# A change to a kernel

A Trainium2 kernel in raw Bass for eight cores. Each change is traced through the code before it is run; then its result is given, and at the end why.

## The inputs

From the reference program:

~~~python
D_MODEL = 1024
BATCH = 1
SEQ = 1024
DEPTH = 1
HEAD_DIM = 64
SWA_Q_HEADS = 8
SWA_KV_HEADS = 2
SWA_GROUP = SWA_Q_HEADS // SWA_KV_HEADS
WINDOW = 128
BLOCK = 128
FOX_HEADS = 8
ROPE_THETA = 10000.0
SWA_Q_W = SWA_Q_HEADS * HEAD_DIM
SWA_KV_W = SWA_KV_HEADS * HEAD_DIM
FOX_W = FOX_HEADS * HEAD_DIM
MIX_WIDTH = SWA_Q_W + FOX_W
IN_PROJ_W = SWA_Q_W + 2 * SWA_KV_W + 3 * FOX_W + FOX_HEADS
PEER_HEADS = 8
PEER_N_KEYS = 128
PEER_N_EXPERTS = PEER_N_KEYS ** 2
PEER_QUERY_DIM = 256
PEER_HALF = PEER_QUERY_DIM // 2
PEER_TOPK = 16
PEER_CHUNK = 128
PLE_DIM = 256
RMS_EPS = 1e-6
kernel_name = "hymba_swa_fox_peer_layer"
_drawn_inputs = setup_inputs
def setup_inputs(seed: int = 0) -> dict:
    key = jax.random.key(seed)
    ks = jax.random.split(key, 20)
    f32 = jnp.float32
    D = D_MODEL
    def nrm(k, shape, scale):
        return jax.random.normal(k, shape, f32) * scale
    def gain(k, shape):
        return 1.0 + 0.02 * jax.random.normal(k, shape, f32)
    return {
        "x": jax.random.normal(ks[0], (BATCH, SEQ, D), f32),
        "p": jax.random.normal(ks[1], (DEPTH, BATCH, SEQ, PLE_DIM), f32),
        "norm_mix_g": gain(ks[2], (DEPTH, D)),
        "w_in": nrm(ks[3], (DEPTH, D, IN_PROJ_W), D ** -0.5),
        "b_forget": jax.random.uniform(ks[4], (DEPTH, FOX_HEADS), f32, 1.0, 4.0),
        "sinks": nrm(ks[5], (DEPTH, SWA_Q_HEADS), 0.5),
        "g_out_a": gain(ks[6], (DEPTH, SWA_Q_W)),
        "g_out_b": gain(ks[7], (DEPTH, FOX_W)),
        "w_out": nrm(ks[8], (DEPTH, MIX_WIDTH, D), MIX_WIDTH ** -0.5),
        "norm_ffn_g": gain(ks[9], (DEPTH, D)),
        "w_query": nrm(ks[10], (DEPTH, D, PEER_HEADS * PEER_QUERY_DIM), D ** -0.5),
        "sub_keys": nrm(ks[11], (DEPTH, 2, PEER_N_KEYS, PEER_HALF), PEER_HALF ** -0.5),
        "expert_u": nrm(ks[12], (DEPTH, PEER_N_EXPERTS, D), D ** -0.5),
        "expert_v": nrm(ks[13], (DEPTH, PEER_N_EXPERTS, D), PEER_HEADS ** -0.5),
        "norm_ple_g": gain(ks[14], (DEPTH, D)),
        "w_ple_gate": nrm(ks[15], (DEPTH, D, D), D ** -0.5),
        "w_ple_proj": nrm(ks[16], (DEPTH, PLE_DIM, D), PLE_DIM ** -0.5),
        "norm_final_g": gain(ks[17], (D,)),
    }
def setup_inputs(seed=0):
    import zlib
    import numpy as np
    out = dict(_drawn_inputs(seed))
    spreads = {}
    factors = {'sinks': 7.428,
     'g_out_a': 10.719,
     'g_out_b': 11.135,
     'norm_ffn_g': 10.625,
     'norm_ple_g': 64.0,
     'norm_final_g': 8.299}
    for name, (base, spread) in spreads.items():
        noise = np.random.default_rng([zlib.crc32(name.encode()), seed]).standard_normal(out[name].shape)
        drawn = base * np.exp(spread * noise) if base else spread * noise
        out[name] = __import__('jax').numpy.asarray(drawn.astype(out[name].dtype))
    for name, factor in factors.items():
        out[name] = (out[name] * factor).astype(out[name].dtype)
    return out
~~~

## The kernel

This version passes the check below. Parts that the changes do not touch are left out, as marked.

~~~python
from contextlib import ExitStack
import numpy as np
import concourse.bass as bass
from concourse import mybir
F32 = mybir.dt.float32
F32R = mybir.dt.float32r
BF16 = mybir.dt.bfloat16
U32 = mybir.dt.uint32
ACT = mybir.ActivationFunctionType
ALU = mybir.AluOpType
AX = mybir.AxisListType
NCORES = 8
P = 128
T = 1024
NB = T // P
# ... lines 16 to 18 left out
HALF = 512
HEAD = 64
SWA_HEADS, SWA_KV, FOX_HEADS = 8, 2, 8
PAIRS = 4
# ... lines 23 to 29 left out
PEER_HEADS, KEYS, TOPK = 8, 128, 16
SEL = PEER_HEADS * TOPK
# ... lines 32 to 34 left out
LOWEST = -3.4e38
SCALE = HEAD ** -0.5
def spread(ap, at, n):
    shape = list(ap.shape)
    return ap.unsqueeze(at).broadcast_to(shape[:at] + [n] + shape[at:])
def joined(ap):
    return ap.rearrange("p a b -> p (a b)")
class Tools:
    def __init__(self, nc):
        self.nc, self.held = nc, []
    def sem(self, name):
        self.held.append(self.nc.alloc_semaphore(name=name))
        return self.held[-1]
    def sems(self, name, n):
        return [self.sem(f"{name}{s}") for s in range(n)]
    def recycle(self):
        self.nc.clear_and_free_semaphores(self.held)
        self.nc.all_engine_barrier()
        self.held = []
    def sb(self, ctx, name, shape, dt=F32, side="left"):
        return ctx.enter_context(self.nc.sbuf_tensor(name, shape, dt, side=side))
    def ps(self, ctx, name, shape, dt=F32):
        return ctx.enter_context(self.nc.psum_tensor(name, shape, dt))
class Chain:
# ... lines 59 to 66 stand in the diff
    pe.matmul(out, lhs_hi, rhs_lo, start=False, stop=False)
    return pe.matmul(out, lhs_lo, rhs_hi, start=False, stop=last)
class Pieces:
    VALUES, QUERIES, KEYS = range(0, DC), range(DC, 2 * DC), range(2 * DC, 2 * DC + PAIRS)
    N = KEYS.stop
    RAW, SLOTS = 5, 3
    def __init__(self, tl, first, ctx, d):
        self.d = d
        self.hi = tl.sb(ctx, "piece_hi", [P, self.SLOTS, D], F32R, "right")
        self.lo = tl.sb(ctx, "piece_lo", [P, self.SLOTS, D], F32R, "right")
        self.gain = tl.sb(ctx, "piece_gain", [P, DC], F32, "right")
        self.gain_loaded = tl.sem("piece_gain_loaded")
        self.loaded = first.sems("piece_loaded", self.N - 1) + [tl.sem("piece_last_loaded")]
# ... lines 80 to 113 left out
    def gain_keys(self, pool, p):
        pool.wait_ge(self.loaded[p], 16)
        rows = self.held(p).rearrange("p (k f) -> p k f", k=DC)
        pool.tensor_tensor(rows, rows, spread(self.gain[:], 2, P), ALU.mult).then_inc(self.gained, 1)
    def split_hi(self, act, p):
# ... lines 119 to 121 left out
        if p in self.KEYS:
            act.wait_ge(self.gained, p - self.KEYS.start + 1)
            act.copy(self.parts(p)[0], self.held(p)).then_inc(self.hi_ready, 1)
        else:
            act.mul(self.parts(p)[0], self.held(p), self.row_gain(p)).then_inc(self.hi_ready, 1)
    def split_lo(self, engine, p):
        hi, lo = self.parts(p)
        engine.wait_ge(self.hi_ready, p + 1)
        if p in self.KEYS:
            q = engine.tensor_tensor(lo, self.held(p), hi.bitcast(F32), ALU.subtract)
        else:
            q = engine.scalar_tensor_tensor(out=lo, in0=self.held(p), scalar=self.row_gain(p), in1=hi.bitcast(F32),
                                            op0=ALU.mult, op1=ALU.subtract)
        q.then_inc(self.last_lo_ready if p == self.N - 1 else self.lo_ready, 1)
def keep_fox_values(dve, v, rstd, t, product):
    return dve.tensor_scalar(v[:, t, V_FOX:V_KEEP].rearrange("p (n w) -> p n w", n=2),
                             product[:, V_FOX:2 * HALF - V_FOX].rearrange("p (n w) -> p n w", n=2)[:, :, 0:V_PART],
                             rstd[:, t:t + 1], None, ALU.mult)
def values_and_queries(nc, tl, d, const, banks, h, v, swa_k, queries, xt_hi, xt_lo, rstd, pieces):
# ... lines 141 to 143 left out
    PARTS = [slice(n * DC // 2, (n + 1) * DC // 2) for n in range(2)]
# ... lines 145 to 149 left out
    with ExitStack() as ctx:
# ... lines 151 to 169 left out
        rstd_ready = tl.sem("mix_rstd_ready")
# ... lines 171 to 177 left out
        def cols(i):
            return slice(ORDER[i] * P, (ORDER[i] + 1) * P)
# ... lines 180 to 230 left out
        def _(act):
            def hi(i):
                act.wait_ge(xt_loaded[i], 16)
                act.copy(xt_hi[:, :, cols(i)], xt_in[:, i % XT]).then_inc(hi_ready, 1)
            def hi_part(i, part):
                act.wait_ge(xt_part_loaded[part * len(TOGETHER) + i], 16)
                act.copy(xt_hi[:, PARTS[part], cols(i)], xt_in[:, i, PARTS[part]]).then_inc(hi_ready, 1)
            def stats(i):
# ... lines 239 to 242 left out
                act.activation(square[:, i % 2, :], source(i), ACT.Square,
                               accum_out=ssq[:, t:t + 1]).then_inc(squared, 1)
                act.wait_ge(squared, i + 1)
                act.activation(root[:, t:t + 1], ssq[:, t:t + 1], ACT.Sqrt, scale=1.0 / D,
# ... lines 247 to 276 left out
            for p in pieces.KEYS[:pieces.SLOTS]:
                pieces.split_hi(act, p)
        @block.vector
        def _(dve):
# ... lines 281 to 288 left out
            def invert(i):
                t = ORDER[i]
                dve.wait_ge(rooted, i + 1)
                dve.reciprocal(rstd[:, t:t + 1], root[:, t:t + 1]).then_inc(rstd_ready, 1)
            def keep(i):
                o = out[turn_of(i) % OUTS]
                t = ORDER[i]
                dve.wait_ge(rstd_ready, i + 1)
                dve.wait_ge(out_ready, i + 1)
                if t >= PREV:
                    dve.tensor_scalar(v[:, t, 0:V_FOX], o[:, 0, 0:V_FOX], rstd[:, t:t + 1], None, ALU.mult)
                    dve.tensor_scalar(swa_k[:, t - PREV, :], o[:, 1, V_PART:V_PART + P], rstd[:, t:t + 1], None, ALU.mult)
                keep_fox_values(dve, v, rstd, t, joined(o)).then_inc(out_read, 1)
# ... lines 302 to 332 left out
            dve.tensor_scalar(queries[:], joined(out[Q_TURN % OUTS]), rstd[:, OWN:OWN + 1], None, ALU.mult) \
                .then_inc(out_read, 1)
            split(pieces.KEYS[:pieces.SLOTS])
            keep(NB - 2)
        @block.gpsimd
        def _(pool):
# ... lines 339 to 341 left out
            for p in pieces.KEYS[:pieces.SLOTS]:
                pieces.gain_keys(pool, p)
        @block.tensor
        def _(pe):
# ... lines 346 to 363 left out
            def own_queries():
                bank_free(Q_TURN)
                for k in range(DC):
                    pieces.wait_split(pe, DC + k)
                    w = pieces.parts(DC + k)
                    for n in range(2):
                        now = slice(n * HALF, (n + 1) * HALF)
                        q = three_passes(pe, out[Q_TURN % OUTS][:, n, :], xt_hi[:, k, cols(0)], xt_lo[:, k, cols(0)],
                                         w[0][:, now], w[1][:, now], k == 0, k == DC - 1)
# ... lines 373 to 383 left out
def keys_and_decay(nc, tl, ctx, d, const, banks, xt_hi, xt_lo, rstd, v, swa_k, queries, pieces, att, scratch):
# ... lines 385 to 397 left out
    z, z_neg, neg_abs, e, soft, low, log_f, after = (
        tl.sb(ctx, f"kd_{n}", [P, NB, FOX_HEADS])
        for n in ("z", "z_neg", "neg_abs", "e", "soft", "low", "log_f", "after"))
# ... lines 401 to 416 left out
    step = tl.sem("kd_step")
# ... lines 418 to 438 left out
    def halves(u):
        return slice(u * HEAD, (u + 1) * HEAD)
# ... lines 441 to 455 left out
    def keep_head_hi(act, c, u):
        act.copy(att["fox_k"][2 * c + u][halves(u), :], keys_f32[halves(u), :]).then_inc(hi_read, 1)
# ... lines 458 to 476 left out
        for rows, n, part in ((att["key_rows"], 0, key_hi), (att["key_rows"], 1, key_lo),
                              (query_rows, 2, query_hi), (query_rows, 3, query_lo)):
# ... lines 479 to 481 left out
    def scalar(act):
# ... lines 483 to 494 left out
        act.copy(rstd_row[:, 0:HALF], turned[:, 0].rearrange("p c t -> p (c t)")).then_inc(row_ready, 1)
# ... lines 496 to 498 left out
        act.copy(token_sums[:], total[:, 0, 0:NB * FOX_HEADS]).then_inc(sums_kept, 1)
        act.wait_ge(turned_ready, 1)
        for kind in (FOX, SWA):
            for u in range(2):
                for to in range(2):
                    q = act.mul(heads_of(kind, "hi", u, to), turned[halves(u), kind, :, :], SCALE)
# ... lines 505 to 507 left out
    def gpsimd(pool):
        pool.memset(head_pick[:], 0.0).then_inc(pick_cleared, 1)
        pool.wait_ge(rstd_split, 1)
        for part, of in ((rstd_diag_hi, rstd_hi), (rstd_diag_lo, rstd_lo)):
            pool.tensor_tensor(part[:], spread(const["ident"][:], 1, NB), spread(of[:].bitcast(F32), 2, P), ALU.mult) \
# ... lines 513 to 520 left out
        pool.tensor_tensor(att["fox_rows"][:], spread(query_rows[:].bitcast(F32), 1, FOX_HEADS),
                           spread(head_pick[:], 2, P), ALU.mult).then_inc(masked, 1)
    def vector(dve):
        chain = Chain(dve, step)
        def scale(c):
# ... lines 526 to 528 left out
            dve.tensor_tensor(keys_f32[:], joined(out[c % 2][:]), rstd_row[:], ALU.mult) \
                .then_inc(scaled_ready, 1)
        def rotate(x, heads, block_of, to):
# ... lines 532 to 534 left out
            for s in range(2):
                now = slice(s * HEAD // 2, (s + 1) * HEAD // 2)
                dve.tensor_tensor(part[:, :, s, :], view[:, :, 1 - s, :], spread(sin[:, block_of, now], 1, heads),
                                  ALU.mult)
            chain.step(dve.tensor_tensor(straight[:, to, 0:n].rearrange("p (g f) -> p g f", g=heads),
                                         x.rearrange("p (g f) -> p g f", g=heads),
                                         spread(cos[:, block_of, :], 1, heads), ALU.mult))
            dve.tensor_tensor(x, straight[:, to, 0:n], partner[:, to, 0:n], ALU.add).then_inc(rotated, 1)
        keep_fox_values(dve, v, rstd, VALUES_ORDER[-1], joined(banks["turned"][:]))
        chain.step(dve.tensor_copy(rstd_hi[:], rstd[:]))
        dve.tensor_tensor(rstd_lo[:], rstd[:], rstd_hi[:].bitcast(F32), ALU.subtract).then_inc(rstd_split, 1)
        dve.tensor_copy(att["ident16"][:], const["ident"][:])
        dve.wait_ge(small_loaded, 16 * N_SMALL)
        chain.step(dve.tensor_tensor(z[:], v[:, :, V_FORGET:V_KEEP], spread(bias[:], 1, NB), ALU.add))
        dve.tensor_scalar(low[:], z[:], 0.0, None, ALU.min)
        chain.step(dve.tensor_scalar(z_neg[:], z[:], -1.0, None, ALU.mult))
# ... lines 551 to 553 left out
        chain.step(dve.tensor_tensor(log_f[:], low[:], soft[:], ALU.subtract))
        chain.step(dve.memset(after[:, OWN, :], 0.0))
        for t in reversed(range(OWN)):
            w = dve.tensor_tensor(after[:, t, :], after[:, t + 1, :], log_f[:, t + 1, :], ALU.add)
            if t:
                chain.step(w)
# ... lines 560 to 563 left out
        scale(0)
# ... lines 565 to 568 left out
        dve.tensor_scalar(att["neg_sinks"][:], att["sinks"][:], -1.0, None, ALU.mult)
        scale(1)
        dve.wait_ge(summed, 1)
        chain.step(dve.tensor_tensor(sums[:], joined(total[0:FOX_HEADS, :, :]), key_mask[:], ALU.add))
        chain.step(dve.tensor_copy(key_hi[:], sums[:]))
        chain.step(dve.tensor_tensor(key_lo[:], sums[:], key_hi[:].bitcast(F32), ALU.subtract))
        own = slice(OWN * P, T)
        dve.tensor_scalar(query_hi[:], key_hi[:, own].bitcast(F32), -1.0, None, ALU.mult)
        dve.tensor_scalar(query_lo[:], key_lo[:, own].bitcast(F32), -1.0, None, ALU.mult).then_inc(parts_ready, 1)
        dve.wait_ge(turned_ready, 1)
        for kind in (FOX, SWA):
            dve.wait_ge(q_hi_ready, (FOX, SWA).index(kind) + 1)
            for u in range(2):
                for to in range(2):
                    q = dve.scalar_tensor_tensor(out=heads_of(kind, "lo", u, to), in0=turned[halves(u), kind, :, :],
                                                 scalar=SCALE, in1=heads_of(kind, "hi", u, u).bitcast(F32),
                                                 op0=ALU.mult, op1=ALU.subtract)
        q.then_inc(q_ready, 1)
        keep_lo(dve, 1)
        scale(2)
# ... lines 589 to 597 left out
        scale(3)
    def tensor(pe):
        def keys(c):
            p = pieces.KEYS[c]
            w = pieces.parts(p)
            pieces.wait_split(pe, p)
            if c >= 2:
                pe.wait_ge(scaled_ready, c - 1)
            for n in range(2):
                now = slice(n * HALF, (n + 1) * HALF)
                for k in range(DC):
                    rows = slice(k * P, (k + 1) * P)
                    q = three_passes(pe, out[c % 2][:, n, :], w[0][:, rows], w[1][:, rows],
                                     xt_hi[:, k, now], xt_lo[:, k, now], k == 0, k == DC - 1)
            q.then_inc(pieces.used, 1)
        keys(0)
# ... lines 614 to 621 left out
        keys(1)
        pe.wait_ge(logs_ready, 1)
        in_block = total[:, 0, 0:NB * FOX_HEADS]
        pe.matmul(in_block, later[:], joined(log_f[:]), start=True, stop=False)
        pe.matmul(in_block, ones[:].bitcast(F32), joined(after[:]), start=False, stop=True).then_inc(token_summed, 1)
# ... lines 627 to 636 left out
        keys(2)
# ... lines 638 to 642 left out
        keys(3)
    sems = {"small_loaded": (small_loaded, 16 * N_SMALL), "keys": lo_read, "scaled": scaled_ready, "masked": masked,
# ... lines 645 to 648 left out
def attention(nc, tl, ctx, const, v, att, ready, keep_last, keys_used, banks, mixed, h, w, loaded, norms, ahead):
# ... lines 650 to 679 left out
    act_t, halves = norms["act_t"], [slice(n * HALF, (n + 1) * HALF) for n in range(2)]
    product_of = (banks["wide"], banks["y"])
    OUT = 0
# ... lines 683 to 690 left out
    def vector(dve):
        def maximum(u, c):
# ... lines 693 to 695 left out
            if u in FOX:
                dve.tensor_reduce(neg_max[:, u:u + 1], joined(fox_s[u][:]), AX.X, ALU.max,
                                  negate=True).then_inc(max_ready[u], 1)
                return
            dve.tensor_reduce(neg_cap[:], swa_s[:], AX.X, ALU.max, negate=True).then_inc(capped, 1)
# ... lines 701 to 711 left out
        def take(u, c):
# ... lines 713 to 718 left out
            dve.tensor_tensor(total[:], row_sum[:, 2:4], sink_e[:], ALU.add).then_inc(totalled, 1)
# ... lines 720 to 726 left out
        for c in range(PAIRS):
# ... lines 728 to 738 left out
            dve.tensor_tensor(mixed[:, fox_at:fox_at + 2 * HEAD].rearrange("p (h d) -> p h d", d=HEAD),
                              o[:, 0:2, :], spread(inv[:, 0:2], 2, HEAD), ALU.mult)
            swa = mixed[:, 0:SWA_HEADS * HEAD].rearrange("p (u c d) -> p u c d", u=2, d=HEAD)
            dve.tensor_tensor(swa[:, :, c, :], o[:, 2:4, :], spread(inv[:, 2:4], 2, HEAD),
                              ALU.mult).then_inc(o_read, 1)
        dve.wait_ge(loaded["row_gains"], 16)
        dve.wait_ge(mixed_turned, 2)
        for i, k in enumerate(LATE[2:]):
            q = dve.tensor_scalar(act_t[:, k, :], turned_at(len(EARLY) + 2 + i), w["row_gains"][:, OUT, k:k + 1], None,
                                  ALU.mult)
        q.then_inc(act_t_ready[1], 1)
        dve.wait_ge(norms["rooted"], 1)
        dve.reciprocal(norms["rstd"][:, OUT, 0:2], norms["root"][:, OUT, 0:2]).then_inc(norms["rstd_ready"], 1)
        dve.wait_ge(norms["rstd_ready"], 1)
        for n in range(2):
            for g in range(2):
                dve.wait_ge(norms["wide_ready"], 2 * n + g + 1)
                q = dve.scalar_tensor_tensor(out=h[:, halves[n]], in0=product_of[g][:, n, :],
                                             scalar=norms["rstd"][:, OUT, g:g + 1], in1=h[:, halves[n]],
                                             op0=ALU.mult, op1=ALU.add)
# ... lines 759 to 762 left out
    def scalar(act):
        for c in range(PAIRS):
            for u in FOX:
# ... lines 766 to 769 left out
                act.activation(fox_p[:, u, :], joined(fox_s[u][:]), ACT.Exp, bias=neg_max[:, u:u + 1],
                               accum_out=row_sum[:, u:u + 1]).then_inc(prob[u], 1)
# ... lines 772 to 780 left out
            for g in range(2):
                q = act.activation(swa_p[:, g, :], swa_s[:, g, :], ACT.Exp,
                                   bias=neg_max[:, 2 + g:3 + g], accum_out=row_sum[:, 2 + g:3 + g])
            q.then_inc(prob[SWA], 1)
        act.wait_ge(loaded["row_gains"], 16)
        for part, chunks in enumerate((EARLY, LATE[:2])):
            act.wait_ge(mixed_turned, part + 1)
            for i, k in enumerate(chunks):
                q = act.mul(act_t[:, k, :], turned_at(len(EARLY) * part + i), w["row_gains"][:, OUT, k:k + 1])
# ... lines 790 to 793 left out
        for n in range(2):
            act.activation(norms["square"][:, n, :], mixed[:, halves[n]], ACT.Square,
                           accum_out=norms["ssq"][:, OUT, n:n + 1]).then_inc(norms["squared"], 1)
        act.wait_ge(norms["squared"], 2)
        act.activation(norms["root"][:, OUT, 0:2], norms["ssq"][:, OUT, 0:2], ACT.Sqrt, scale=1.0 / HALF,
                       bias=const["eps"][:, 0:1]).then_inc(norms["rooted"], 1)
    def tensor(pe):
        def score(u, c):
# ... lines 802 to 814 left out
            pe.wait_ge(ready["keys"], 2 * c + u + 1)
            for n in range(2):
                now = slice(n * HALF, (n + 1) * HALF)
                out = fox_s[u][:, n, :]
                for part in ("fox_q_hi", "fox_q_lo"):
                    pe.matmul(out, att[part][:, head, :], att["fox_k"][head][:, now],
# ... lines 821 to 824 left out
                q = pe.matmul(out, att["fox_rows"][:, head, :], att["key_rows"][:, now], start=False, stop=True)
# ... lines 826 to 910 left out
def rest(nc, tl, ctx, d, const, h, banks, norms, mixed, ple, w, loaded, stored, out_dram):
    GROUP = 8
    GROUPS = SEL // GROUP
    DIAGS = GROUP
    U_HOME, U_LATER, V_HOME = GROUP, GROUP, PEER_HEADS
    U_RING = U_HOME + U_LATER
    U_SHRINKS = SEL - 2 * TOPK
    GATE_SPLIT = [range(DC // 2), range(DC // 2, DC)]
    GATE_LO_AFTER = (3, GROUP + 3)
    SPLIT = range(SEL - GROUP, SEL)
    WHOLE = range(SPLIT.start)
    ident, eps = const["ident"], const["eps"]
    square, ssq, mean, root, rstd, act_t = (norms[n] for n in ("square", "ssq", "mean", "root", "rstd", "act_t"))
    squared, rooted, rstd_ready, wide_ready, projected, h_ready, h_step = (
        norms[n] for n in ("squared", "rooted", "rstd_ready", "wide_ready", "projected", "h_ready", "h_step"))
# ... lines 926 to 930 left out
    scores = tl.sb(choosing, "scores", [P, PEER_HEADS, 2, KEYS])
# ... lines 932 to 935 left out
    best = tl.sb(ctx, "best", [P, PEER_HEADS, TOPK])
# ... lines 937 to 941 left out
    iota = tl.sb(ctx, "iota", [P, TOPK])
    top_v = tl.sb(ctx, "top_v", [P, 2, TOPK])
    top_p = tl.sb(ctx, "top_p", [P, 2, TOPK], U32)
    left = tl.sb(ctx, "left", [P, 2, KEYS])
    pair_sum = tl.sb(ctx, "pair_sum", [P, TOPK, TOPK])
    pair_left = tl.sb(ctx, "pair_left", [P, TOPK * TOPK])
    neg_best = tl.sb(ctx, "neg_best", [P, PEER_HEADS])
    place = tl.sb(ctx, "place", [P, TOPK], U32)
    digit_u = tl.sb(ctx, "digit_u", [P, 2, TOPK], U32)
    pick = tl.sb(ctx, "pick", [P, 2, TOPK, TOPK])
    key = tl.sb(ctx, "key", [P, 2, TOPK])
    expert = tl.sb(ctx, "expert", [P, SEL], U32)
    expert_half = tl.sb(ctx, "expert_half", [P, 2, TOPK], U32)
    gate_e = tl.sb(ctx, "gate_e", [P, PEER_HEADS, TOPK])
    gate_sum = tl.sb(ctx, "gate_sum", [P, PEER_HEADS])
    gate_inv = tl.sb(ctx, "gate_inv", [P, PEER_HEADS])
# ... lines 958 to 963 left out
    u_slots = [*(u_home[:, n, :] for n in range(U_HOME)), *(u_later[:, n, :] for n in range(U_LATER))]
    v_spare = tl.sb(ctx, "v_spare", [P, 2, D])
    v_slots = [*(v_spare[:, n, :] for n in range(2)), scaled[:], w["gain_ffn"][:], *(v_home[:, n, :] for n in range(V_HOME)),
               *(w["ple_proj"][:, n, :] for n in range(2)), joined(act_t[:]), mixed[:]]
    V_RING = len(v_slots)
    V_EARLY = 4
    LAG, LAG_EARLY = V_RING, V_RING + GROUP
    CATCH_UP = range(SEL // 2, SEL // 2 + 2 * GROUP)
    def v_issued(j):
        if j >= CATCH_UP.stop:
            return j - LAG + 1
# ... lines 975 to 981 stand in the diff
        return (j // U_RING if j < U_SHRINKS else U_SHRINKS // U_RING + (j - U_SHRINKS) // U_LATER) + 1
    def v_row(j, cols=slice(0, D)):
        return v_slots[j % V_RING][:, cols]
    product = tl.sb(ctx, "product", [P, 2, D], BF16)
    dot = tl.sb(ctx, "dot", [P, SEL])
    gelu = tl.sb(ctx, "gelu", [P, SEL])
    coef = tl.sb(ctx, "coef", [P, SEL])
# ... lines 989 to 994 stand in the diff
    OUT_COLS = [GATE_COLS[0], slice(GATE_COLS[0].stop, D)]
    gained = mixed[:, OUT_COLS[0]]
    gate_out = [wide[:, 0, 0:3 * P], wide[:, 1, 0:3 * P], s_bank[0][:, 0:2 * P]]
    iota_loaded = tl.sem("iota_loaded")
    ple_out = tl.sem("ple_out")
    ple_ready = tl.sem("ple_ready")
    mean_ready = tl.sem("mean_ready")
    scaled_ready = tl.sems("scaled_ready", 2)
    turned_ready = norms["turned_ready"]
    act_t_ready = tl.sems("act_t_ready", 2)
    q_ready = tl.sem("q_ready")
    query_ready = tl.sem("query_ready")
# ... lines 1007 to 1012 stand in the diff
    gate_inv_ready = tl.sem("gate_inv_ready")
    gate_ready = tl.sem("gate_ready")
    u_loaded = tl.sems("u_loaded", U_RING)
    v_loaded = tl.sems("v_loaded", V_RING)
    v_half_loaded = tl.sems("v_half_loaded", len(SPLIT))
    dotted = tl.sem("dotted")
    gelu_ready = tl.sem("gelu_ready")
    coef_ready = tl.sem("coef_ready")
    diag_ready = tl.sem("diag_ready")
    summed = tl.sem("summed")
# ... lines 1023 to 1031 left out
    OUT, FFN, PLE_NORM, LAST = range(4)
    halves = [slice(n * HALF, (n + 1) * HALF) for n in range(2)]
    SCORE_AFTER = {1: (0, 1), **{i: (i - 1,) for i in range(3, 2 * PEER_HEADS)}}
    SCORE_AFTER[2 * PEER_HEADS - 1] = (2 * PEER_HEADS - 2, 2 * PEER_HEADS - 1)
    def sync(sp):
        sp.dma_start(w["gate"][:], d["w_ple_gate"].rearrange("(k p) d -> p k d", p=P)).then_inc(loaded["ple_gate"], 16)
        def load_query(c):
            sp.dma_start(w["query"][1][:, c], d["w_query"][PEER_HEADS + c]).then_inc(loaded["query"][2 + c // 4], 16)
# ... lines 1040 to 1044 left out
        for c in range(PEER_HEADS):
            if c not in projected_first:
                load_query(c)
        for n in range(2):
            sp.wait_ge(scaled_ready[n], 1)
            sp.dma_start(out_dram[:, OUT_COLS[n]], scaled[:, OUT_COLS[n]]).then_inc(stored, 16)
        sp.wait_ge(stored, 32)
    def gpsimd(pool):
        def gather(rows, table, index, arrived):
            pool.indirect_dma_start(out=rows, out_offset=None, in_=table,
                                    in_offset=bass.IndirectOffsetOnAxis(ap=index, axis=0)).then_inc(arrived, 16)
# ... lines 1056 to 1062 stand in the diff
            if j >= U_RING:
                pool.wait_ge(dotted, j - (U_RING if j < U_SHRINKS else U_LATER) + 1)
            gather(u_slots[u_slot(j)], d["expert_u"][:, :], expert[:, j:j + 1], u_loaded[u_slot(j)])
        def v_whole(i):
            if i == V_EARLY - 1:
                pool.wait_ge(xn_ready, 1)
            if i == V_EARLY:
                pool.wait_ge(q_ready, 2 * PEER_HEADS)
                pool.wait_ge(ple_out, 1)
            if i >= V_RING:
                pool.wait_ge(summed, i - V_RING + 1)
            gather(v_row(i), v_table, expert[:, i:i + 1], v_loaded[i % V_RING])
        def v_half(j, n):
            if n == 0:
                pool.wait_ge(summed, j - V_RING + 1)
            at = j % TOPK
# ... lines 1079 to 1084 left out
        for i in range(SEL - LAG, WHOLE.stop):
            v_whole(i)
        pool.wait_ge(experts_ready, 2 * PEER_HEADS + 1)
# ... lines 1088 to 1091 left out
        pool.tensor_tensor(gained, h[:, OUT_COLS[0]], w["gain_final"][:, OUT_COLS[0]], ALU.mult) \
            .then_inc(gained_ready, 1)
    def scalar(act):
        done = [2]
        def squares(norm, n, src, cols):
            if done[0] >= 2:
                act.wait_ge(squared, done[0] - 1)
            act.activation(square[:, done[0] % 2, 0:cols.stop - cols.start], src[:, cols], ACT.Square,
                           accum_out=ssq[:, norm, n:n + 1]).then_inc(squared, 1)
            done[0] += 1
        def roots(norm):
            act.wait_ge(mean_ready, norm)
            act.activation(root[:, norm, 0:1], mean[:, norm:norm + 1], ACT.Sqrt, scale=1.0 / D,
                           bias=eps[:, 0:1]).then_inc(rooted, 1)
        def take_turned(i):
            act.wait_ge(turned_ready, 2 * (i - 1) + 1)
            for k in range(DC // 2):
                act.mul(act_t[:, k, :], turned[:, k, :], w["row_gains"][:, i, k:k + 1]).then_inc(act_t_ready[0], 1)
        for n in range(2):
            act.wait_ge(h_ready, n + 1)
            squares(FFN, n, h, halves[n])
            if n == 0:
                take_turned(1)
        roots(FFN)
        for i in range(2 * PEER_HEADS):
            act.wait_ge(q_ready, i + 1)
            if i >= 2:
# ... lines 1119 to 1131 stand in the diff
            act.activation(gelu[:, at], dot[:, at], ACT.Gelu).then_inc(gelu_ready, 1)
        def diagonals(g):
            act.wait_ge(coef_ready, g + 1)
            for j in range(g * GROUP, (g + 1) * GROUP):
                if j >= DIAGS:
                    act.wait_ge(summed, j - DIAGS + 1)
                act.mul(diag[:, j % DIAGS, :], ident[:], coef[:, j:j + 1]).then_inc(diag_ready, 1)
        def gate_weights_hi(k):
            act.mul(w["gate_hi"][:, k, :], w["gate"][:, k, :], w["row_gains"][:, 2, k:k + 1]).then_inc(gate_hi_ready, 1)
        gate_exp(0)
        gate_exp(1)
        for i in range(PEER_HEADS):
            activate(2 * i)
            if i == 0:
                act.wait_ge(ple_out, 1)
                act.copy(ple[:], joined(wide[:])).then_inc(ple_ready, 1)
            if i == PEER_HEADS - 1:
# ... lines 1149 to 1152 left out
            if i == PEER_HEADS - 2:
# ... lines 1154 to 1157 left out
            if i + 2 < PEER_HEADS:
                gate_exp(i + 2)
            diagonals(2 * i + 1)
            if i == PEER_HEADS - 2:
# ... lines 1162 to 1164 left out
        for n in range(2):
            now = slice(n * DC // 2, (n + 1) * DC // 2)
            act.wait_ge(turned_ready, 2 + n + 1)
            act.copy(act_hi[:, now, :], turned[:, now, :]).then_inc(act_hi_ready, 1)
# ... lines 1169 to 1172 left out
        act.wait_ge(rstd_ready, PLE_NORM + 1)
        def sigmoid(n):
            act.wait_ge(wide_ready, 4 + n + 1)
            act.activation(xn[:, GATE_COLS[n]], gate_out[n], ACT.Sigmoid,
                           scale=rstd[:, PLE_NORM, 0:1]).then_inc(sig_ready, 1)
# ... lines 1178 to 1183 left out
        roots(LAST)
        act.wait_ge(gained_ready, 1)
        act.wait_ge(rstd_ready, LAST + 1)
        act.mul(scaled[:, OUT_COLS[0]], gained, rstd[:, LAST, 0:1]).then_inc(scaled_ready[0], 1)
    def vector(dve):
        chain = Chain(dve, step)
        def invert(norm, groups):
            dve.wait_ge(rooted, norm + 1)
            dve.reciprocal(rstd[:, norm, 0:groups], root[:, norm, 0:groups]).then_inc(rstd_ready, 1)
            dve.wait_ge(rstd_ready, norm + 1)
        def whole_norm(norm, parts=2):
# ... lines 1195 to 1243 stand in the diff
                q = dve.tensor_scalar(expert_half[:, n, :], expert[:, SEL - TOPK:SEL], 2.0, float(n), ALU.mult, ALU.add)
            q.then_inc(experts_ready, 1)
        def gates(i):
            dve.wait_ge(gate_e_ready, i + 1)
            dve.reciprocal(gate_inv[:, i:i + 1], gate_sum[:, i:i + 1]).then_inc(gate_inv_ready, 1)
            dve.wait_ge(gate_inv_ready, i + 1)
            dve.tensor_scalar(gate[:, i * TOPK:(i + 1) * TOPK], gate_e[:, i, :], gate_inv[:, i:i + 1], None,
                              ALU.mult).then_inc(gate_ready, 1)
        def coefs(g):
            at = slice(g * GROUP, (g + 1) * GROUP)
            dve.wait_ge(gelu_ready, g + 1)
            dve.wait_ge(gate_ready, g * GROUP // TOPK + 1)
            dve.tensor_tensor(coef[:, at], gelu[:, at], gate[:, at], ALU.mult).then_inc(coef_ready, 1)
        def gate_weights_lo(k):
            dve.wait_ge(gate_hi_ready, k + 1)
            dve.scalar_tensor_tensor(out=w["gate_lo"][:, k, :], in0=w["gate"][:, k, :],
                                     scalar=w["row_gains"][:, 2, k:k + 1], in1=w["gate_hi"][:, k, :].bitcast(F32),
                                     op0=ALU.mult, op1=ALU.subtract).then_inc(gate_lo_ready, 1)
        def take_turned(i):
            dve.wait_ge(turned_ready, 2 * (i - 1) + 2)
            dve.tensor_tensor(act_t[:, DC // 2:DC, :], turned[:, DC // 2:DC, :],
                              spread(w["row_gains"][:, i, DC // 2:DC], 2, P), ALU.mult).then_inc(act_t_ready[1], 1)
        take_turned(1)
        whole_norm(FFN)
        dve.wait_ge(loaded["gains"], 32)
        dve.wait_ge(h_ready, 2)
# ... lines 1270 to 1276 stand in the diff
                j = i * TOPK + k
                dve.wait_ge(u_loaded[u_slot(j)], 16 * u_uses(j))
                if j >= 2:
                    dve.wait_ge(dotted, j - 1)
# ... lines 1281 to 1296 stand in the diff
            coefs(2 * i)
        coefs(GROUPS - 1)
        def split_lo(n):
            now = slice(n * DC // 2, (n + 1) * DC // 2)
            dve.wait_ge(act_hi_ready, n + 1)
            dve.tensor_tensor(act_lo[:, now, :], turned[:, now, :], act_hi[:, now, :].bitcast(F32),
                              ALU.subtract).then_inc(act_lo_ready, 1)
        dve.wait_ge(coef_ready, GROUPS)
        h_chain = Chain(dve, h_step)
        h_chain.n = 2
        def add_row(j, n):
            return dve.scalar_tensor_tensor(out=h[:, halves[n]], in0=v_row(j, halves[n]), scalar=coef[:, j:j + 1],
                                            in1=h[:, halves[n]], op0=ALU.mult, op1=ALU.add)
        def add_sum(n):
            return dve.tensor_tensor(h[:, halves[n]], h[:, halves[n]], y[:, n, :], ALU.add)
        for n, j in enumerate(SPLIT):
            if n == SUMS_AT:
                dve.wait_ge(summed, WHOLE.stop)
                add_sum(1)
                h_chain.step(add_sum(0))
            dve.wait_ge(v_loaded[j % V_RING], 16 * (j // V_RING + 1))
            if j < SPLIT[-1]:
                h_chain.step(add_row(j, 0))
            else:
                add_row(j, 0).then_inc(h_ready, 1)
        for n, j in enumerate(SPLIT):
            dve.wait_ge(v_half_loaded[n], 16)
            if j < SPLIT[-1]:
                h_chain.step(add_row(j, 1))
# ... lines 1326 to 1332 left out
        for n, cols in enumerate(GATE_COLS):
            dve.wait_ge(sig_ready, n + 1)
            dve.tensor_tensor(ple[:, cols], ple[:, cols], xn[:, cols], ALU.mult).then_inc(part_ready, 1)
            dve.wait_ge(part_ready, n + 1)
            dve.tensor_tensor(h[:, cols], h[:, cols], ple[:, cols], ALU.add).then_inc(h_ready, 1)
        dve.wait_ge(h_ready, 4 + len(GATE_COLS))
        dve.scalar_tensor_tensor(out=product[:, 0, cols], in0=h[:, cols], scalar=1.0, in1=h[:, cols], op0=ALU.mult,
                                 op1=ALU.mult, accum_out=ssq[:, LAST, 2:3]).then_inc(last_squared, 1)
        dve.wait_ge(last_squared, 1)
        whole_norm(LAST, len(GATE_COLS))
        dve.scalar_tensor_tensor(out=scaled[:, OUT_COLS[1]], in0=h[:, OUT_COLS[1]], scalar=rstd[:, LAST, 0:1],
                                 in1=w["gain_final"][:, OUT_COLS[1]], op0=ALU.mult,
                                 op1=ALU.mult).then_inc(scaled_ready[1], 1)
    def tensor(pe):
# ... lines 1347 to 1350 left out
        def query_product(i, ks):
            pe.wait_ge(loaded["query"][i // 4], 16 if i < PEER_HEADS else 64)
            for k in ks:
                q = pe.matmul(q_out[i % 2], w["query"][i // PEER_HEADS][:, i % PEER_HEADS, k, :], act_t[:, k, :],
# ... lines 1355 to 1357 left out
        first, second = range(DC // 2), range(DC // 2, DC)
        for k in first:
# ... lines 1360 to 1362 left out
        turn(1, h)
        query_product(1, first)
        pe.wait_ge(act_t_ready[1], 1)
        for i in range(2):
            query_product(i, second)
        pe.wait_ge(loaded["keys"], 16)
        for i in range(1, 2 * PEER_HEADS):
            if i >= 2:
                pe.wait_ge(query_ready, i - 1)
                query_product(i, range(DC))
            for j in SCORE_AFTER.get(i, ()):
# ... lines 1374 to 1379 stand in the diff
        for n in range(2):
            for k in range(PLE // P):
                q = pe.matmul(wide[:, n, :], w["p_t"][:, k, :], w["ple_proj"][:, k, halves[n]],
                              start=(k == 0), stop=(k == PLE // P - 1))
        q.then_inc(ple_out, 1)
        for j in WHOLE:
            pe.wait_ge(diag_ready, j + 1)
            pe.wait_ge(v_loaded[j % V_RING], 16 * (j // V_RING + 1))
            for n in range(2):
                q = pe.matmul(y[:, n, :], diag[:, j % DIAGS, :], v_row(j, halves[n]), start=(j == 0),
                              stop=(j == WHOLE[-1]))
# ... lines 1391 to 1408 left out
        for g in range(len(GATE_COLS)):
            by_hi(g, first)
        pe.wait_ge(act_lo_ready, 1)
        for g in range(len(GATE_COLS)):
            by_lo(g, first)
# ... lines 1414 to 1447 left out
def program(nc, d, out):
    with ExitStack() as top:
        tl = Tools(nc)
# ... lines 1451 to 1454 left out
        loaded = {n: nc.alloc_semaphore(name=f"{n}_loaded")
                  for n in ("row_gains", "gains", "ple", "out", "keys", "ple_gate")}
# ... lines 1457 to 1467 left out
        first = Tools(nc)
        pieces = Pieces(tl, first, acts, d)
        rstd = tl.sb(att_ctx, "rstd_mix", [P, NB])
        values_and_queries(nc, first, d, const, banks, h, v, swa_k, queries, xt_hi, xt_lo, rstd, pieces)
        first.recycle()
# ... lines 1473 to 1499 left out
        keys, ready, keep_last = keys_and_decay(nc, tl, keys_ctx, d, const, banks, xt_hi, xt_lo, rstd, v, swa_k, queries,
# ... lines 1501 to 1510 left out
        w["keys"] = tl.sb(late, "sub_keys", [P, 2, KEYS], F32, "right")
        norms = {n: tl.sb(late, n, shape, dt, "right") for n, shape, dt in (
            ("act_t", [P, DC, P], F32), ("square", [P, 2, HALF], BF16), ("ssq", [P, 4, 3], F32), ("mean", [P, 4], F32),
            ("root", [P, 4, 2], F32), ("rstd", [P, 4, 2], F32))}
        query_a = tl.sb(late, "w_query", [P, PEER_HEADS, DC, P], F32, "right")
        query_b = tl.sb(late, "w_out_then_query", [P, PEER_HEADS, DC, P], F32, "right")
# ... lines 1517 to 1519 left out
        norms.update({n: tl.sem(n) for n in ("squared", "rooted", "rstd_ready", "wide_ready", "projected", "turned_ready",
                                             "h_ready", "h_step")})
        attend = attention(
            nc, tl, att_ctx, const, v, att, ready, keep_last, (pieces.used, DC + PAIRS), banks, mixed, h, w, loaded, norms,
            [(w["row_gains"][:], d["row_gains"][:, :, :], loaded["row_gains"]),
             (w["out"], d["w_out"].rearrange("(k p) d -> p k d", p=P), loaded["out"]),
             *((w[g][:], d[g].partition_broadcast(P), loaded["gains"]) for g in ("gain_ffn", "gain_final")),
             (w["keys"][:], d["sub_keys"].rearrange("c p k -> p c k"), loaded["keys"]),
# ... lines 1528 to 1532 left out
        in_turn(nc, keys, attend, rest(nc, tl, late, d, const, h, banks, norms, mixed, ple, w, loaded, stored, out))
# ... lines 1534 to 1570 left out
def constants():
    row = np.arange(ROWS)
    return {
        "ident": np.eye(P, dtype=np.float32),
        "iota": np.arange(TOPK, dtype=np.float32),
# ... lines 1576 to 1585 left out
    before = np.where((k > q) & (core > 0), 0.0, NEG)
# ... lines 1587 to 1593 left out
def kernel(**inputs):
# ... lines 1595 to 1600 left out
    for core in range(NCORES):
        order = [(core + 1 + t) % NB for t in range(NB)]
        own = slice(core * P, (core + 1) * P)
# ... lines 1604 to 1614 left out
~~~

## The check

Each version is built for the chip and then run in the instruction-level simulator with its race detector on. The run must end, and the outputs must be finite and agree with the reference within bounds. A version can fail by a data race, a semaphore race, a deadlock, NaN or inf, wrong values, a read of memory that it has not written, or a refusal by the build. The simulator fills memory that was never written with NaN and refuses most reads of bytes that still belong to an earlier tile.

## Change 1, to the kernel above

~~~diff
--- before.py
+++ after.py
@@ -59,8 +59,12 @@
     def __init__(self, engine, sem):
         self.engine, self.sem, self.n = engine, sem, 0
     def step(self, instruction):
+        self.mark(instruction)
+        self.marked()
+    def mark(self, instruction):
         self.n += 1
         instruction.then_inc(self.sem, 1)
+    def marked(self):
         self.engine.wait_ge(self.sem, self.n)
 def three_passes(pe, out, lhs_hi, lhs_lo, rhs_hi, rhs_lo, first=True, last=True):
     pe.matmul(out, lhs_hi, rhs_hi, start=first, stop=False)
@@ -975,7 +979,7 @@
         if j in CATCH_UP:
             n = j - CATCH_UP.start + 1
             return CATCH_UP.start - LAG_EARLY + n + n // 2
-        return max(j - LAG_EARLY + 1, min(j - LAG + 1, V_EARLY), 0)
+        return max(j - LAG_EARLY + 1, min(j - LAG + 1, V_EARLY), int(j >= 0))
     def u_slot(j):
         return j % U_RING if j < U_SHRINKS else U_HOME + j % U_LATER
     def u_uses(j):
@@ -989,6 +993,7 @@
     q_out = [x[:, 0, 0:P] for x in (wide, y)]
     s_bank = [banks["small"][:, s, :] for s in range(2)]
     s_out = [b[:, 0:KEYS] for b in s_bank]
+    CHOOSE_PARTS = 19
     SUMS_AT = len(SPLIT) - 2
     STAY_WARM = 8
     GATE_COLS = [slice(0, 3 * P), slice(3 * P, 6 * P), slice(6 * P, D)]
@@ -1007,6 +1012,7 @@
     s_ready = tl.sem("s_ready")
     scores_ready = tl.sem("scores_ready")
     step = tl.sem("step")
+    first_pair_ready = tl.sem("first_pair_ready")
     experts_ready = tl.sem("experts_ready")
     best_ready = tl.sem("best_ready")
     gate_e_ready = tl.sem("gate_e_ready")
@@ -1056,7 +1062,9 @@
         v_table = d["expert_v"][:, :]
         v_half_table = v_table.rearrange("n (s f) -> (n s) f", s=2)
         def u_row(j):
-            if j % GROUP == 0:
+            if j == 0:
+                pool.wait_ge(first_pair_ready, 1)
+            elif j == 1 or j % GROUP == 0:
                 pool.wait_ge(experts_ready, j // GROUP + 1)
             if j == U_HOME:
                 pool.wait_ge(q_ready, PEER_HEADS)
@@ -1119,13 +1127,12 @@
                 act.wait_ge(s_ready, i - 1)
             act.copy(query[:, i % 2, :], q_out[i % 2]).then_inc(query_ready, 1)
             for j in SCORE_AFTER.get(i, ()):
-                act.wait_ge(rstd_ready, FFN + 1)
                 act.wait_ge(s_ready, j + 1)
-                act.mul(scores[:, j // 2, j % 2, :], s_out[j % 2], rstd[:, FFN, 0:1]).then_inc(scores_ready, 1)
+                act.copy(scores[:, j // 2, j % 2, :], s_out[j % 2]).then_inc(scores_ready, 1)
         def gate_exp(i):
             act.wait_ge(best_ready, i + 1)
             act.activation(gate_e[:, i, :], best[:, i, :], ACT.Exp, bias=neg_best[:, i:i + 1],
-                           accum_out=gate_sum[:, i:i + 1]).then_inc(gate_e_ready, 1)
+                           scale=rstd[:, FFN, 0:1], accum_out=gate_sum[:, i:i + 1]).then_inc(gate_e_ready, 1)
         def activate(g):
             at = slice(g * GROUP, (g + 1) * GROUP)
             act.wait_ge(dotted, (g + 1) * GROUP)
@@ -1195,49 +1202,100 @@
             dve.wait_ge(squared, 2 * norm + 2)
             dve.tensor_reduce(mean[:, norm:norm + 1], ssq[:, norm, 0:parts], AX.X, ALU.add).then_inc(mean_ready, 1)
             invert(norm, 1)
-        def experts(i, first, bits):
+        def digits(first, bits):
             now = slice(first, first + 8)
-            n = 1 << bits
             dve.tensor_scalar(digit_u[:, 0, now], place[:, now], bits, None, ALU.logical_shift_right)
-            chain.step(dve.tensor_scalar(digit_u[:, 1, now], place[:, now], n - 1, None, ALU.bitwise_and))
-            chain.step(dve.tensor_tensor(pick[:, :, now, 0:n], spread(digit_u[:, :, now], 3, n),
+            chain.mark(dve.tensor_scalar(digit_u[:, 1, now], place[:, now], (1 << bits) - 1, None, ALU.bitwise_and))
+        def picks(first, bits):
+            now, n = slice(first, first + 8), 1 << bits
+            chain.mark(dve.tensor_tensor(pick[:, :, now, 0:n], spread(digit_u[:, :, now], 3, n),
                                          spread(spread(iota[:, 0:n], 1, 8), 1, 2), ALU.is_equal))
-            chain.step(dve.tensor_tensor(pick[:, :, now, 0:n], pick[:, :, now, 0:n], spread(top_p[:, :, 0:n], 2, 8),
+        def picked(first, bits):
+            now, n = slice(first, first + 8), 1 << bits
+            chain.mark(dve.tensor_tensor(pick[:, :, now, 0:n], pick[:, :, now, 0:n], spread(top_p[:, :, 0:n], 2, 8),
                                          ALU.mult))
-            chain.step(dve.tensor_reduce(key[:, :, now], pick[:, :, now, 0:n], AX.X, ALU.add))
-            dve.scalar_tensor_tensor(out=expert[:, i * TOPK + first:i * TOPK + first + 8], in0=key[:, 0, now],
+        def keys(first, bits):
+            now, n = slice(first, first + 8), 1 << bits
+            chain.mark(dve.tensor_reduce(key[:, :, now], pick[:, :, now, 0:n], AX.X, ALU.add))
+        def experts(i, first, known=0):
+            now = slice(first + known, first + 8)
+            dve.scalar_tensor_tensor(out=expert[:, i * TOPK + now.start:i * TOPK + now.stop], in0=key[:, 0, now],
                                      scalar=float(KEYS), in1=key[:, 1, now], op0=ALU.mult,
                                      op1=ALU.add).then_inc(experts_ready, 1)
-        def choose(i):
-            dve.wait_ge(scores_ready, 2 * i + 2)
-            s = [scores[:, i, c, :] for c in range(2)]
-            for c in range(2):
-                q = dve.max(top_v[:, c, 0:8], s[c])
-            chain.step(q)
+        few = pair_left[:, 0:64]
+        def top_keys(i, s):
             for c in range(2):
                 dve.max_index(top_p[:, c, 0:8], top_v[:, c, 0:8], s[c])
-            few = pair_left[:, 0:64]
-            chain.step(dve.tensor_tensor(few.rearrange("p (a b) -> p a b", a=8), spread(top_v[:, 0, 0:8], 2, 8),
+            chain.mark(dve.tensor_tensor(few.rearrange("p (a b) -> p a b", a=8), spread(top_v[:, 0, 0:8], 2, 8),
                                          spread(top_v[:, 1, 0:8], 1, 8), ALU.add))
-            chain.step(dve.max(best[:, i, 0:8], few))
-            chain.step(dve.max_index(place[:, 0:8], best[:, i, 0:8], few))
-            experts(i, 0, 3)
+        def choose(i, part):
+            if part:
+                chain.marked()
+            s = [scores[:, i, c, :] for c in range(2)]
+            if part == 0:
+                dve.wait_ge(scores_ready, 2 * i + 2)
+                for c in range(2):
+                    q = dve.max(top_v[:, c, 0:8], s[c])
+                chain.mark(q)
+            elif part == 1:
+                top_keys(i, s)
+            elif part == 2:
+                chain.mark(dve.max(best[:, i, 0:8], few))
+            elif part == 3:
+                chain.mark(dve.max_index(place[:, 0:8], best[:, i, 0:8], few))
+            elif part == 4:
+                digits(0, 3)
+            elif part == 5:
+                picks(0, 3)
+            elif part == 6:
+                picked(0, 3)
+            elif part == 7:
+                keys(0, 3)
+            elif part == 8:
+                experts(i, 0, int(i == 0))
+                for c in range(2):
+                    q = dve.match_replace(left[:, c, :], top_v[:, c, 0:8], s[c], LOWEST)
+                chain.mark(q)
+            elif part == 9:
+                for c in range(2):
+                    q = dve.max(top_v[:, c, 8:16], left[:, c, :])
+                chain.mark(q)
+            elif part == 10:
+                for c in range(2):
+                    dve.max_index(top_p[:, c, 8:16], top_v[:, c, 8:16], left[:, c, :])
+                chain.mark(dve.tensor_tensor(pair_sum[:], spread(top_v[:, 0, :], 2, TOPK),
+                                             spread(top_v[:, 1, :], 1, TOPK), ALU.add))
+            elif part == 11:
+                chain.mark(dve.match_replace(pair_left[:], best[:, i, 0:8], joined(pair_sum[:]), LOWEST))
+            elif part == 12:
+                chain.mark(dve.max(best[:, i, 8:16], pair_left[:]))
+            elif part == 13:
+                chain.mark(dve.max_index(place[:, 8:16], best[:, i, 8:16], pair_left[:]))
+            elif part == 14:
+                digits(8, 4)
+            elif part == 15:
+                picks(8, 4)
+            elif part == 16:
+                picked(8, 4)
+            elif part == 17:
+                keys(8, 4)
+            else:
+                experts(i, 8)
+                dve.tensor_scalar(neg_best[:, i:i + 1], best[:, i, 0:1], rstd[:, FFN, 0:1], -1.0, ALU.mult,
+                                  ALU.mult).then_inc(best_ready, 1)
+        def choose_first():
             for c in range(2):
-                q = dve.match_replace(left[:, c, :], top_v[:, c, 0:8], s[c], LOWEST)
+                dve.wait_ge(s_ready, c + 1)
+                q = dve.max(top_v[:, c, 0:8], s_out[c])
             chain.step(q)
-            for c in range(2):
-                q = dve.max(top_v[:, c, 8:16], left[:, c, :])
-            chain.step(q)
-            for c in range(2):
-                dve.max_index(top_p[:, c, 8:16], top_v[:, c, 8:16], left[:, c, :])
-            flat = joined(pair_sum[:])
-            chain.step(dve.tensor_tensor(pair_sum[:], spread(top_v[:, 0, :], 2, TOPK),
-                                         spread(top_v[:, 1, :], 1, TOPK), ALU.add))
-            chain.step(dve.match_replace(pair_left[:], best[:, i, 0:8], flat, LOWEST))
-            chain.step(dve.max(best[:, i, 8:16], pair_left[:]))
-            chain.step(dve.max_index(place[:, 8:16], best[:, i, 8:16], pair_left[:]))
-            experts(i, 8, 4)
-            dve.tensor_scalar(neg_best[:, i:i + 1], best[:, i, 0:1], -1.0, None, ALU.mult).then_inc(best_ready, 1)
+            top_keys(0, s_out)
+            chain.marked()
+            dve.scalar_tensor_tensor(out=expert[:, 0:1], in0=top_p[:, 0, 0:1], scalar=float(KEYS), in1=top_p[:, 1, 0:1],
+                                     op0=ALU.mult, op1=ALU.add).then_inc(first_pair_ready, 1)
+            chain.mark(dve.max(best[:, 0, 0:8], few))
+            dve.wait_ge(scores_ready, 2)
+            for part in range(3, CHOOSE_PARTS):
+                choose(0, part)
         def half_experts():
             dve.wait_ge(experts_ready, 2 * PEER_HEADS)
             for n in range(2):
@@ -1270,7 +1328,9 @@
         dve.scalar_tensor_tensor(out=xn[:], in0=h[:], scalar=rstd[:, FFN, 0:1], in1=w["gain_ffn"][:],
                                  op0=ALU.mult, op1=ALU.mult).then_inc(xn_ready, 1)
         dve.wait_ge(iota_loaded, 16)
-        choose(0)
+        choose_first()
+        for part in range(CHOOSE_PARTS):
+            choose(1, part)
         dve.wait_ge(xn_ready, 1)
         for i in range(PEER_HEADS):
             for k in range(TOPK):
@@ -1281,16 +1341,14 @@
                 dve.scalar_tensor_tensor(out=product[:, j % 2, :], in0=u_slots[u_slot(j)], scalar=1.0,
                                          in1=xn[:], op0=ALU.mult, op1=ALU.mult,
                                          accum_out=dot[:, j:j + 1]).then_inc(dotted, 1)
-                if k == GROUP - 1:
-                    if i == 0:
-                        choose(1)
-                    else:
-                        coefs(2 * i - 1)
+                if i + 2 < PEER_HEADS:
+                    for part in range(CHOOSE_PARTS * k // TOPK, CHOOSE_PARTS * (k + 1) // TOPK):
+                        choose(i + 2, part)
+                if i and k == GROUP - 1:
+                    coefs(2 * i - 1)
                 if i == PEER_HEADS - 1 and k in GATE_LO_AFTER:
                     for g in GATE_SPLIT[GATE_LO_AFTER.index(k)]:
                         gate_weights_lo(g)
-            if i + 2 < PEER_HEADS:
-                choose(i + 2)
             if i + 2 == PEER_HEADS - 1:
                 half_experts()
             gates(i)
@@ -1374,6 +1432,8 @@
                 pe.wait_ge(query_ready, j + 1)
                 if j >= 2:
                     pe.wait_ge(scores_ready, j - 1)
+                if j == 2:
+                    pe.wait_ge(first_pair_ready, 1)
                 pe.matmul(s_out[j % 2], query[:, j % 2, :], w["keys"][:, j % 2, :],
                           start=True, stop=True).then_inc(s_ready, 1)
         pe.wait_ge(loaded["ple"], 32)
~~~

### Trace

1. The hunks in order.
 - `Chain.step` is split into `mark` (count, increment) and `marked` (wait).
 - `v_issued` has a floor of 1 for `j >= 0`.
 - `CHOOSE_PARTS = 19` and the semaphore `first_pair_ready` are new.
 - `u_row(0)` waits on `first_pair_ready`; `u_row(1)` waits on `experts_ready`.
 - ACT copies `scores` unscaled, without the `rstd_ready` wait, and `gate_exp` gets `scale=rstd`.
 - `experts` is cut into stages, `choose` into parts 0 to 18, and `choose_first` reads `s_out` in PSUM.
 - The DVE loop spreads `choose(i + 2)` over the 16 dots of head i.
 - PE waits on `first_pair_ready` before score product 2.

2. `Chain`. `step` still increments then waits for `n`, so old users are unchanged. With `mark`, the wait moves to the next part, where `if part: chain.marked()` waits for the latest count. Only DVE increments and awaits `step`, and only one choose chain is open at once.

3. Part coverage. k=0 gives range(0,1), k=7 gives range(8,9), k=15 gives range(17,19). Thresholds 19k//16 are contiguous, so all 19 parts run once. Loop i=0 runs choose(2), i=5 runs choose(7), i=6 and 7 none. Heads 0 and 1 run before the loop. Every head is covered.

4. Dependences inside `choose`. Part 1 reads `top_v` after part 0's mark; the mark on the second `max` covers the first because VectorE's queue is strict FIFO. Part 2 reads `few` after part 1's mark; part 3 reads `best`, part 4 `place`, part 5 `digit_u`, part 6 `pick`, part 7 `pick`, part 8 `key`, each behind `marked`. Part 9 reads `left` after part 8's mark. Part 10 reads `top_v` whole after 9, and parts 11 to 18 each read behind the previous mark. `top_p` 8:16 is written before part 10's marked add, and first read in part 16. The dots between touch `product`, `dot`, `xn` and U slots only.

5. Does the next head overwrite something still read? Part 0 has no `marked`. It writes `top_v[..0:8]`, last read in part 10, whose mark was awaited in part 11. `top_p` is last read in part 16, awaited in part 17. `pair_left` is last read in part 13, awaited in 14. `key[8:16]`, read by the unmarked `experts(i, 8)`, is next written in part 17 of the next head, many awaited marks later.

6. `choose_first`. It waits `s_ready` 1 and 2, takes both maxima from `s_out`, steps, finds indices and forms `few`. `few` is the 8x8 sum table, whose best cell is place 0: top index of each half. Expert 0 is therefore `top_p[:,0,0] * 128 + top_p[:,1,0]`, at most 16383, exact in fp32. `experts(0, 0, 1)` then writes columns 1 to 7 only, so column 0 is not rewritten under Pool's gather. The unsigned inputs convert to fp32 inside VectorE. `max_index` takes its values from SBUF and its data from PSUM; the Trainium skill's PSUM page allows VectorE PSUM reads and exempts this pair from its one-PSUM-input limit.

7. Parts 3 to 18 for head 0 use `scores`, after `dve.wait_ge(scores_ready, 2)`. `act.copy` of fp32 leaves the same values, so `match_replace` in part 8 finds the `top_v` values taken from PSUM. The mark on `max(best[:, 0, 0:8], few)` is awaited at part 3.

8. Are the PSUM scores kept long enough? Product 2 overwrites `s_out[0]`. PE waits `scores_ready` 1 and `first_pair_ready` 1. The latter comes after `chain.marked()` behind both `max_index` reads. Product 3 follows on the same PE stream, so `s_out[1]` is covered too.

9. A bank question: ACT's `act.copy(scores..., s_out[j % 2])` and DVE's `dve.max(top_v..., s_out[c])` both wait only on `s_ready`. Nothing orders these reads of one bank. The skill's PSUM page counts ScalarE read against VectorE read as a collision on the chip. The bytes are only read, so no ordinary data race exists; whether the detector counts read pairs is not settled by the printed lines. In attention, ACT reads `turned_at(len(EARLY) + 0..1)` and DVE `turned_at(len(EARLY) + 2 + i)` after the same `mixed_turned` 2, possibly in one bank, but `turned_at` is left out. This stays open.

10. Could the PE wait close a cycle? DVE before `first_pair_ready` needs `gains`, `h_ready` 2, the FFN norm, `iota_loaded` and `s_ready` 2. Products 0 and 1 follow queries 0 and 1 (`SCORE_AFTER[1] = (0, 1)`), before any new wait. ACT's copies of them need only `s_ready`. The iota load's issuing line is left out. No printed line makes DVE need product 2 first.

11. Scaling. `rstd` is positive, so selection order is kept. `neg_best` is `best0 * rstd * -1`, and ACT computes `exp(rstd * best - rstd * best0)`, equal to the old exponent up to rounding. ACT's read of `rstd` lost its direct wait. DVE awaited `rstd_ready` in `invert` before issuing `neg_best`, whose `best_ready` increment ACT awaits. That closes it. Pointer scale and bias are legal for ScalarE, and a pointer plus an immediate for `tensor_scalar`.

12. Pool. `experts_ready` counts 1, 2 for head 0, 3, 4 for head 1. `u_row(1)` waits 1, `u_row(8)` 2, `u_row(16)` 3, `u_row(120)` 16. Half experts run after loop 5, when choose(7) has ended, and bring 17.

13. `v_issued(-1)` is 0 and `v_issued(0)` is 1; at j=16 the old term also reaches 1, at j=17 it is 2. So row 0 is gathered early, once. The calling loop is left out; the tail's start `SEL - LAG` = 112 equals `v_issued(127)`, which fits issue after `u_row(j)`. `expert[:, 0:1]` is then ready. The slot is `v_spare[0]`, which had no wait of its own. Attention's work precedes it through `s_ready`, `query_ready` and DVE's own order.

14. ACT and DVE loops. `gate_exp(i + 2)` waits `best_ready` i+3, given at k=15 of loop i, earlier than before. `choose` parts need only `scores_ready`, all 16 of which ACT gives before `gate_exp(0)`. At k=7, `coefs(2 * i - 1)` for i=1 needs `gate_ready` 1, given by `gates(0)`. For i=7 it needs 7, given by `gates(6)`. No new cycle appears.

15. Weighing. Values, ordering and semaphore counts close. The riskiest new access is DVE's read of `s_out`: against PE's overwrite it is closed by `if j == 2: pe.wait_ge(first_pair_ready, 1)`. The concurrent ACT read of the same bank remains possible as a bank conflict, the only ranked fault. The forecast is a pass, with that reservation.

Verdict before the run: it passes the check (chance of passing: 72 in 100).

### Result

The version failed with a data race.

~~~text
PsumBankConflict: PSUM bank conflict (core 0): Activation READ(small) and the earlier DVE READ(small) both use PSUM bank 6, partitions 0-31, and nothing orders them: the earlier instruction is DVE instruction #174 and engine Activation is only synchronized with DVE instructions through #171.
Prior Instruction I-1718 : DVE Max wait:S[s_ready]>=1 out=[dt.float32@top_v_set:[[32, 128], [1, 8]]] in=[dt.float32@small_set:[[1024, 128], [1, 128]]] 
Current Instruction I-1057 : ACT TensorCopy wait:S[s_ready]>=1 out=[dt.float32@scores_set:[[2048, 128], [1, 128]]] in=[dt.float32@small_set:[[1024, 128], [1, 128]]]  update:S[scores_ready]++1
~~~

## Trying a fix

Step 9 found it: DVE instruction #174, `dve.max` on `s_out[0]`, and ACT's copy into `scores` share bank 6 behind `s_ready` 1; #171 is the last DVE instruction ACT knows. ACT's first copy must await `first_pair_ready`, which follows the DVE maxima and index reads of both banks.

~~~diff
--- before.py
+++ after.py
@@ -1129,4 +1129,6 @@
             for j in SCORE_AFTER.get(i, ()):
                 act.wait_ge(s_ready, j + 1)
+                if j == 0:
+                    act.wait_ge(first_pair_ready, 1)
                 act.copy(scores[:, j // 2, j % 2, :], s_out[j % 2]).then_inc(scores_ready, 1)
         def gate_exp(i):
~~~

All four DVE reads of `s_out` now precede both ACT copies, and ACT's own order covers j = 1. No cycle appears: queries 0 and 1 are copied before the wait, DVE needs only `s_ready` 2, and it awaits `scores_ready` only after raising `first_pair_ready`. No count changes. What remains is a second fault hidden by the first, most likely around the early gather into `v_spare` or the interleaved parts. Chance of passing: 86 in 100.

The patched version passed the check.

The pass confirms that `first_pair_ready` orders DVE's `s_out` reads before both ACT copies; the patched version was not run on a chip. The patch cures the fault and gives up the overlap of those reads with the copies and ACT's later queue work. "must await" is too strong: DVE awaiting `scores_ready` 2 before its `s_out` reads would order them too. "needs only `s_ready` 2" omits `loaded["gains"]`, `h_ready`, the FFN norm and `iota_loaded`.

## Why change 1 failed

The deciding rule is the Trainium skill's PSUM rule, which the check enforces: two different engines may not use one bank and quadrant at once, reads against reads included. Before the change DVE waited for `scores_ready` and read `scores` in SBUF, so ACT alone read the score products in PSUM.

A chip can be harmed: by the skill, overlapping ScalarE and VectorE reads raise `PSUM_COLLISION` (status 1004) and mostly return wrong data. This kernel's overlap on a chip is not run.

The trace in hindsight. Step 9 found the pair and the rule, then left it open with "whether the detector counts read pairs is not settled by the printed lines". The check counts a PSUM bank conflict as a data race, and the skill's rule names reads against reads, so "The bytes are only read" closed nothing. The comparison with `turned_at` rested on lines left out and gave no evidence of safety.

Comparing `dve.wait_ge(s_ready, c + 1)` with `act.wait_ge(s_ready, j + 1)` shows one producer releasing both readers, with no wait between them.

Step 15 called the conflict "possible" and still forecast a pass. Its "Values, ordering and semaphore counts close" was false on ordering: the two readers of step 9 had no order between them. Step 8 settled PE's overwrite of the banks correctly, but that wait ordered PE and not ACT; in the patched version `scores_ready` 1 already implies it. Step 7 said that parts 3 to 18 for head 0 use `scores`; only part 8 reads it, in `match_replace`. That slip hid no fault.

To carry over. When a change adds a second engine as a user of a PSUM bank and 32-partition quadrant, look for an order between the two engines' accesses, by a direct wait or through a chain of waits. A shared wait on the producer alone does not give that order, and the conflict remains even when both only read.
